# A change to a kernel

A Trainium2 kernel in raw Bass. Each change is traced through the code before it is run; then its result is given, and at the end why.

## The inputs

From the reference program:

~~~python
D_MODEL = 1024
BATCH = 1
SEQ = 256
DEPTH = 2
CHUNK = 64
Q_BLOCK = 128
RMS_EPS = 1e-6
ROPE_THETA = 10000.0
NEG_INF = -1e30
A_HEADS = 16
A_KV_HEADS = 2
A_GROUP = A_HEADS // A_KV_HEADS
A_HEAD_DIM = 64
A_WINDOW = 128
A_WIN_CHUNKS = A_WINDOW // CHUNK
B_HEADS = 8
B_Q_LORA = 384
B_KV_LORA = 256
B_NOPE = 64
B_ROPE = 32
B_V = 64
B_QK = B_NOPE + B_ROPE
D_FF = 4 * D_MODEL
IN_SPLITS = (A_HEADS * A_HEAD_DIM, A_KV_HEADS * A_HEAD_DIM, A_KV_HEADS * A_HEAD_DIM,
             B_Q_LORA, B_KV_LORA + B_ROPE, D_MODEL, D_MODEL)
IN_COLS = sum(IN_SPLITS)
IN_OFFSETS = tuple(int(v) for v in np.cumsum(IN_SPLITS)[:-1])
kernel_name = "hybrid_swa_sink_mla_gated_encoder"
_drawn_inputs = setup_inputs
def setup_inputs(seed: int = 0) -> dict:
    key = jax.random.key(seed)
    ks = jax.random.split(key, 24)
    def w(k, shape, fan_in):
        return jax.random.normal(k, shape, jnp.float32) * fan_in ** -0.5
    def gain(k, n):
        return 1.0 + 0.05 * jax.random.normal(k, (DEPTH, n), jnp.float32)
    x = jax.random.normal(ks[0], (BATCH, SEQ, D_MODEL), jnp.float32)
    positions = jnp.broadcast_to(jnp.arange(SEQ, dtype=jnp.int32)[None, :], (BATCH, SEQ))
    return {
        "x": x,
        "positions": positions,
        "g_mix_pre": gain(ks[1], D_MODEL),
        "g_mix_post": gain(ks[2], D_MODEL),
        "g_mlp_pre": gain(ks[3], D_MODEL),
        "g_mlp_post": gain(ks[4], D_MODEL),
        "w_in": w(ks[5], (DEPTH, D_MODEL, IN_COLS), D_MODEL),
        "b_gate": 0.1 * jax.random.normal(ks[6], (DEPTH, 2, D_MODEL), jnp.float32),
        "sinks": 0.5 * jax.random.normal(ks[7], (DEPTH, A_HEADS), jnp.float32),
        "q_norm": gain(ks[8], B_Q_LORA),
        "kv_norm": gain(ks[9], B_KV_LORA),
        "w_uq": w(ks[10], (DEPTH, B_Q_LORA, B_HEADS * B_QK), B_Q_LORA),
        "w_ukv": w(ks[11], (DEPTH, B_KV_LORA, B_HEADS * (B_NOPE + B_V)), B_KV_LORA),
        "w_oa": w(ks[12], (DEPTH, A_HEADS * A_HEAD_DIM, D_MODEL), A_HEADS * A_HEAD_DIM),
        "w_ob": w(ks[13], (DEPTH, B_HEADS * B_V, D_MODEL), B_HEADS * B_V),
        "w_out": w(ks[14], (DEPTH, D_MODEL, D_MODEL), D_MODEL),
        "w_mlp_in": w(ks[15], (DEPTH, D_MODEL, D_FF), D_MODEL),
        "w_mlp_out": w(ks[16], (DEPTH, D_FF, D_MODEL), D_FF),
    }
def setup_inputs(seed=0):
    import zlib
    import numpy as np
    out = dict(_drawn_inputs(seed))
    spreads = {}
    factors = {'sinks': 8.0}
    for name, (base, spread) in spreads.items():
        noise = np.random.default_rng([zlib.crc32(name.encode()), seed]).standard_normal(out[name].shape)
        drawn = base * np.exp(spread * noise) if base else spread * noise
        out[name] = __import__('jax').numpy.asarray(drawn.astype(out[name].dtype))
    for name, factor in factors.items():
        out[name] = (out[name] * factor).astype(out[name].dtype)
    return out
~~~

## The kernel

This version passes the check below. Parts that the changes do not touch are left out, as marked.

~~~python
from contextlib import ExitStack
import concourse.bass as bass
import numpy as np
from concourse import mybir
F32 = mybir.dt.float32
F32R = mybir.dt.float32r
I32 = mybir.dt.int32
BF16 = mybir.dt.bfloat16
ALU = mybir.AluOpType
ACT = mybir.ActivationFunctionType
AX = mybir.AxisListType.X
P = 128
D = 1024
SEQ = 256
DEPTH = 2
CHUNK = 64
TT = SEQ // P
KD = D // P
EPS = 1e-6
THETA = 10000.0
NEG = -1e30
AH, AKV, AD = 16, 2, 64
AG = AH // AKV
BH, BQL, BKL, BN, BR, BV = 8, 384, 256, 64, 32, 64
BQK = BN + BR
# ... lines 26 to 31 stand in the diff
SCALE_A = AD ** -0.5
SCALE_B = BQK ** -0.5
NCHUNK = SEQ // CHUNK
BK = BQK + NCHUNK
NPAIR = AG // 2
NGAIN = KD + KD + KQ + KV
# ... lines 38 to 44 stand in the diff
NL = len(LOADS)
NP = 2 * NL
RAW = 4
RING = 4
MJ = DFF // COL
L_MLP = 32
L_LOOP = L_MLP + 6
# ... lines 52 to 59 stand in the diff
    return (0, cut) if p % 2 == 0 else (cut, nk)
QUANTA = ([("A", 1, 0, 0, NPAIR), ("A", 0, 0, 0, 8), ("A", 1, 1, NPAIR, NPAIR)]
          + [("A", c, g, NPAIR * g, NPAIR) for g in range(AKV) for c in (2, 3)]
          + [("B", 0, 0, h, 4) for h in (0, 4)] + [("B", 1, 0, h, 2) for h in (0, 2, 4, 6)])
NQ = len(QUANTA)
NA = sum(q[0] == "A" for q in QUANTA)
CONST_STEPS = 10
NROUND = 10
P_STEP = 28
# ... lines 69 to 72 left out
def fill_order():
    out = [("x", t, h) for t in range(TT) for h in range(2)]
    out += [("cq", 0), ("cq", 1), ("angles",), ("ckv",), ("kA",), ("kpe",), ("qpe",)]
# ... lines 76 to 81 left out
FILLS = fill_order()
NF = len(FILLS)
FILL = {name: i for i, name in enumerate(FILLS)}
HI_KINDS = ("x", "cq", "ckv", "mix", "xm", "h")
HI_FILL = {name: i for i, name in enumerate(f for f in FILLS if f[0] in HI_KINDS)}
# ... lines 87 to 93 stand in the diff
SUM_PARTS = [(n, h) for n in SUMS for h in range(2 if n[0] in ("mixpost", "mlppost") else 1)]
NPART = len(SUM_PARTS)
WIDTH = {"x": D, "cq": BQL, "ckv": BKL, "mixpost": D, "xm": D, "mlppost": D}
class Pos:
    def __init__(self, l, j=None):
        self.l, self.j = l, j
    def count(self, per_layer, n, per_j=0):
        value = self.l * per_layer + n
        return value if self.j is None else value + self.j * per_j
class Steps:
    def __init__(self, eng, sem, per_layer=0, per_j=0):
        self.eng, self.sem, self.per_layer, self.per_j, self.n, self.pos = eng, sem, per_layer, per_j, 0, None
# ... lines 106 to 109 left out
def build(nc, x_d, pos_d, g_mix_pre, g_mix_post, g_mlp_pre, g_mlp_post, w_in, b_gate, sinks_d, q_norm,
          kv_norm, w_uq, w_ukv, w_oa, w_ob, w_out, w_mlp_in, w_mlp_out, out_d):
    ctx = ExitStack()
    with ctx:
        def sb(name, shape, dt=F32):
            return ctx.enter_context(nc.sbuf_tensor(name, shape, dt))
        def sem(name):
            return ctx.enter_context(nc.semaphore(name))
        raw = sb("raw", [P, RAW, 4 * COL])
        w_hi = sb("w_hi", [P, RING, 2 * COL], F32R)
        w_lo = sb("w_lo", [P, RING, 2 * COL], F32R)
        s1_both = sb("s1_both", [P, 2, KD, SEQ], F32R)
        s1_hi, s1_lo = s1_both[:, 0], s1_both[:, 1]
        s2_hi = sb("s2_hi", [P, KD, SEQ], F32R)
        s2_lo = sb("s2_lo", [P, KD, SEQ], F32R)
# ... lines 125 to 131 left out
        latent = sb("latent", [P, TT, BQL + BKL + BR])
        k_a = tok[:, 1, COL:D].rearrange("p (t g c) -> p t g c", t=TT, g=AKV)
# ... lines 134 to 139 left out
        qT_b = sb("qT_b", [BK, BH, SEQ])
# ... lines 141 to 159 left out
        gain_rows, gain_rest = post_g[0:DEPTH * KD, 0, 0:P], post_g[0:DEPTH * (NGAIN - KD), 1, 0:P]
# ... lines 161 to 170 left out
        acc = [ctx.enter_context(nc.psum_tensor(f"acc{i}", [P, COL], F32)) for i in range(4)]
        sc = [ctx.enter_context(nc.psum_tensor(f"sc{i}", [P, COL], F32)) for i in range(2)]
        tp = [ctx.enter_context(nc.psum_tensor(f"tp{i}", [P, COL], F32)) for i in range(2)]
        raw_full = [sem(f"raw_full{i}") for i in range(RAW)]
        hi_ready = sem("hi_ready")
        lo_ready = sem("lo_ready")
        piece_used = sem("piece_used")
# ... lines 178 to 181 left out
        x_loaded = [sem(f"x_loaded{t}") for t in range(TT)]
        x_ready = [sem(f"x_ready{t}") for t in range(TT)]
        sums_ready = sem("sums_ready")
        rstd_ready = sem("rstd_ready")
        latent_out = sem("latent_out")
        proj_out = sem("proj_out")
        q_multiplied = sem("q_multiplied")
        angle_rows = sem("angle_rows")
        pool_roped = sem("pool_roped")
# ... lines 191 to 212 left out
        first_loaded = sem("first_loaded")
# ... lines 214 to 216 left out
        rest_loaded = sem("rest_loaded")
# ... lines 218 to 237 left out
        def raw_view(p):
            n, N = p // 2, LOADS[p // 2][2]
            k0, k1 = piece_rows(p)
# ... lines 241 to 247 left out
        def split_view(buf, p):
            k0, k1 = piece_rows(p)
# ... lines 250 to 274 left out
        h_banks = sc + tp
        def q_col(i):
            kind, t, g, h, n = QUANTA[i]
            return t * AKV * NPAIR + h if kind == "A" else TT * AH + t * BH + h
# ... lines 279 to 289 left out
            steps.link(eng.tensor_tensor(tmp, q[:, :, ::-1, :], sn, ALU.mult))
            steps.link(eng.tensor_tensor(q, q, cs, ALU.mult))
            return eng.tensor_tensor(q, q, tmp, ALU.add)
        block = ctx.enter_context(nc.Block())
        @block.sync
# ... lines 295 to 304 stand in the diff
            def load(pos, n, src, wait=True):
                _, nk, N = LOADS[n]
                if wait:
                    raw_free(pos, n)
                sp.dma_start(raw[:, n % RAW, 0:nk * N].rearrange("p (k n) -> p k n", k=nk),
                             src.rearrange("(k p) n -> p k n", p=P)).then_inc(raw_full[n % RAW], 16)
            for l in range(DEPTH):
# ... lines 312 to 318 stand in the diff
                            raw_free(pos, n)
                            for k in range(KQ):
                                sp.dma_start(raw[:, n % RAW, k * BH * (d1 - d0):(k + 1) * BH * (d1 - d0)]
                                             .rearrange("p (h d) -> p h d", h=BH),
                                             heads[:, k, :, d0:d1]).then_inc(raw_full[n % RAW], 16)
                            n += 1
                    for h in range(2):
# ... lines 326 to 339 stand in the diff
                    n += 1
                sp.dma_start(bias_g[:, :], b_gate[l].rearrange("a d -> (a d)").partition_broadcast(P))\
                    .then_inc(bias_loaded, 16)
                for c in range(4):
                    if c == 3:
                        for i, src in enumerate((g_mix_post, g_mlp_post)):
                            sp.dma_start(post_g[:, i, :], src[l].partition_broadcast(P)).then_inc(post_loaded, 16)
                    for h in range(2):
                        load(pos, n, w[h * COL:(h + 1) * COL, C_GATE + c * COL:C_GATE + (c + 1) * COL])
                        n += 1
                for src, h, c in ((w_oa, 0, 0), (w_oa, 1, 0), (w_oa, 0, 1), (w_ob, 0, 0), (w_oa, 1, 1), (w_ob, 0, 1),
                                  (w_out, 0, 0), (w_out, 0, 1), (w_out, 1, 0), (w_out, 1, 1)):
                    load(pos, n, src[l][h * COL:(h + 1) * COL, c * COL:(c + 1) * COL])
                    n += 1
                assert n == L_MLP
                def mlp_in(pos, n, j):
                    for h in range(2):
                        load(pos, n + h, w_mlp_in[l][h * COL:(h + 1) * COL, bass.ts(j, COL)])
                def mlp_out(pos, n, j):
                    for c in range(2):
                        load(pos, n + c, w_mlp_out[l][bass.ts(j, COL), c * COL:(c + 1) * COL])
# ... lines 361 to 363 left out
                with sp.Fori(0, LOOP_J) as j:
# ... lines 365 to 372 left out
            for t in range(TT):
                for c in range(2):
                    sp.wait_ge(x_ready[t], 4 * DEPTH + c + 1)
                    cols = slice(c * COL, (c + 1) * COL)
                    sp.dma_start(out_d[0, t * P:(t + 1) * P, cols], x[:, t, cols]).then_inc(stored[2 * t + c], 16)
            for done in stored:
                sp.wait_ge(done, 16)
        @block.gpsimd
        def _(pool):
# ... lines 382 to 402 left out
            def to_rstd(pos, name):
                c = SUMS[name]
                v = var[:, c:c + 1]
                pool.wait_ge(sums_ready, pos.count(NPART, SUM_PARTS.index((name, 0)) + 1))
                steps.link(g.tensor_tensor(v, sums[:, 0, c:c + 1], norm_k[:, 0], ALU.add))
                if (name, 1) in SUM_PARTS:
                    pool.wait_ge(sums_ready, pos.count(NPART, SUM_PARTS.index((name, 1)) + 1))
                    steps.link(g.tensor_tensor(v, v, sums[:, 1, c:c + 1], ALU.add))
                g.tensor_tensor(rstd[:, c:c + 1], v, norm_k[:, 1], ALU.pow).then_inc(rstd_ready, 1)
            def pool_rope(q, heads, half, t, stride):
                return rope(g, steps, gate_a[:, 1, 0:COL], q, heads, half, t, stride)
# ... lines 414 to 447 left out
            for l in range(DEPTH):
# ... lines 449 to 452 left out
                    to_rstd(pos, ("x", t))
                if l == 0:
                    pool.wait_ge(rstd_ready, TT)
                    chunk_rows(qT_b[BQK:BK, :, :], 0, 0, 1.0, 0.0)
                    chunk_rows(kT_b[BQK:BK, :, :], 1 - NCHUNK, 0, 0.0, NEG)
# ... lines 458 to 464 stand in the diff
                        c = SUMS[(name, t)]
# ... lines 466 to 473 stand in the diff
                    scale = rstd[:, SUMS[("x", t)]:SUMS[("x", t)] + 1].unsqueeze(2).to_broadcast([P, 4, AD // 2])
                    for a, table in enumerate((cost[:, t, :], sint[:, t, 1, :])):
                        ins = g.tensor_tensor(scaled_cs[:, a, t], table.unsqueeze(1).to_broadcast([P, 4, AD // 2]), scale,
# ... lines 477 to 493 stand in the diff
                    pool_rope(qb, BH, BR // 2, t, 2).then_inc(pool_roped, 1)
                    pool.wait_ge(pool_roped, pos.count(6, 2 * POOL_ROPED["qB"] + t + 1))
                pool.wait_ge(bank_done(("kpe",)), bank_turn(pos, ("kpe",)))
                g.tensor_copy(kT_b[BN:BQK, 1:BH, :], kT_b[BN:BQK, 0:1, :].to_broadcast([BR, BH - 1, SEQ]))\
# ... lines 498 to 507 left out
                pool.wait_ge(rstd_ready, pos.count(NSUM, c + 2))
# ... lines 509 to 520 left out
        def _(act):
# ... lines 522 to 530 left out
                s.activation(turns[:, :, :], ang[:, :, :], ACT.Sin, scale=0.5).then_inc(sines, 1)
                act.wait_ge(sines, 2)
                s.activation(neg_m[:, 0:1], turns[:, 0, 0:1], ACT.Exp)
            def hi(pos, upto):
                while state[0] <= upto:
# ... lines 536 to 542 stand in the diff
                    act.wait_ge(piece_used, pos.count(NP, p + 1, 8))
                    src, high = in_order(p, raw_view(p), split_view(w_hi, p))
                    s.copy(high, src).then_inc(hi_ready, 1)
                    state[0] += 1
            def turned_hi(pos, name):
                act.wait_ge(tp_full, pos.count(NF, FILL[name] + 1))
                b, kind = bank(name), name[0]
                if kind == "ckv":
                    for t in range(TT):
                        for k in range(KV):
                            i = 2 * t + k
                            ins = s.activation(s2_hi[:, KQ + k, t * P:(t + 1) * P], b[:, i * P:(i + 1) * P], ACT.Copy,
# ... lines 555 to 557 left out
                h, _, k0, nk, t = stationary(name)
                dst = h[:, k0:k0 + nk, t * P:(t + 1) * P]
                src = b[:, 0:nk * P].rearrange("p (k n) -> p k n", k=nk)
                col = {"x": G_PRE + k0, "xm": G_MLP + k0, "cq": G_QN}.get(kind)
                if col is None:
                    s.activation(dst, src, ACT.Copy, scale=0.5 if kind == "mix" else 1.0).then_inc(tp_hi, 1)
                    return
                for k in range(nk):
                    ins = s.activation(dst[:, k, :], src[:, k, :], ACT.Copy, scale=gain[:, col + k:col + k + 1])
                ins.then_inc(tp_hi, 1)
            def turned_copy(pos, name):
# ... lines 569 to 572 left out
                elif name[0] == "kA":
# ... lines 574 to 583 left out
            def nope_copy(dst, h0, src):
                for odd in range(2):
                    ins = s.copy(dst[0:BN, h0 + odd:h0 + 4:2, :],
                                 src[odd * BN:(odd + 1) * BN, :].rearrange("p (h n) -> p h n", h=2))
                ins.then_inc(proj_out, 1)
            def y_high(pos, yi):
                act.wait_ge(pv_done, pos.count(NQ, YLAST[yi] + 1))
                h, _, k0, nk, t = stationary(("y", yi))
                s.copy(h[:, k0:k0 + nk, t * P:(t + 1) * P], acc[2 + yi % 2][:, :].rearrange("p (k n) -> p k n", k=nk))\
                    .then_inc(y_hi, 1)
            def sum_squares(name, part, src):
                c = SUMS[name]
                scale = rstd2_mean[:, name[1]:name[1] + 1] if name[0] == "mlppost" else WIDTH[name[0]] ** -0.5
                return s.activation(squares[:, name[1], part * COL:part * COL + src.free_size()], src, ACT.Square,
                                    scale=scale, accum_out=sums[:, part, c:c + 1])
            def sum_x(pos, name, at):
                act.wait_ge(x_loaded[name[1]], 16)
                act.wait_ge(x_ready[name[1]], pos.count(4, at))
                sum_squares(name, 0, x[:, name[1], :]).then_inc(sums_ready, 1)
            def rs(name):
                c = SUMS[name]
                return rstd[:, c:c + 1]
            def wait_rstd(pos, name):
                act.wait_ge(rstd_ready, pos.count(NSUM, SUMS[name] + 1))
            def used(pos, p, per_j=8):
                act.wait_ge(piece_used, pos.count(NP, RING + p + 1, per_j))
            def post_sums(pos, name, p, between=None):
                t = name[1]
                for c in range(2):
# ... lines 613 to 616 left out
                    sum_squares(name, c, acc[2 * c + t][:, :]).then_inc(sums_ready, 1)
# ... lines 618 to 629 left out
            def h_hi_of(pos, j, k0, p):
                if p is not None:
                    used(pos, p)
                for b in range(2):
                    act.wait_ge(h_ready, pos.count(TT * MJ, TT * j + b + 1, TT))
                    s.copy(s2_hi[:, k0 + 2 * b:k0 + 2 * b + 2, :], bank_of_h(tok, b)).then_inc(h_hi, 1)
            def exps(pos, i):
# ... lines 637 to 642 left out
                for a in range(n):
                    ins = s.activation(probs[:, i % 2, a * w:(a + 1) * w], sc[i % 2][:, a * w:(a + 1) * w],
# ... lines 645 to 648 left out
            for l in range(DEPTH):
                pos = Pos(l)
                if l == 0:
                    act.wait_ge(gains_now, 1)
                    turned_hi(pos, ("x", 0, 0))
                    hi(pos, 1)
                turned_hi(pos, ("x", 0, 1))
                hi(pos, 3)
# ... lines 657 to 659 left out
                    sum_x(pos, ("x", t), 2)
                hi(pos, 6)
                for t in range(TT):
                    act.wait_ge(latent_out, pos.count(2 * TT, t + 1))
                    sum_squares(("cq", t), 0, latent[:, t, 0:BQL]).then_inc(sums_ready, 1)
# ... lines 665 to 678 stand in the diff
                        s.activation(v_ends[early, 1], v[late], ACT.Copy, scale=rs(("x", t))[late])
                        for half, rows in enumerate((early, late)):
# ... lines 681 to 691 stand in the diff
                hi(pos, 20)
                used(pos, 17)
                for t in range(TT):
                    s.copy(gate_b[:, t, 0:BH * BR], sc[0][:, t * BH * BR:(t + 1) * BH * BR]).then_inc(proj_out, 1)
# ... lines 696 to 702 stand in the diff
                hi(pos, 25)
                turned_copy(pos, ("qpe",))
                hi(pos, 26)
                for c, p in ((0, 25), (1, 27)):
                    hi(pos, p + 3 - c)
                    used(pos, p)
                    nope_copy(kT_b, 4 * c, acc[2 * c])
                    for t in range(TT):
                        ins = s.copy(v_b[:, t, 4 * c * BV:4 * (c + 1) * BV], acc[2 * c + 1][:, t * 4 * BV:(t + 1) * 4 * BV])
                    ins.then_inc(proj_out, 1)
                for r in range(NROUND):
                    for i in (2 * r - 1, 2 * r):
# ... lines 715 to 720 left out
                        if i % 2 == 1:
# ... lines 722 to 724 left out
                            hi(pos, P_STEP + 3 + 2 * r)
# ... lines 726 to 794 left out
        def _(dve):
            v = nc.vector
            steps = Steps(dve, vec_step)
            dve.sem_inc(lo_ready, 2 * RAW)
            for done in tp_done:
                dve.sem_inc(done, 1)
# ... lines 801 to 805 left out
            v.tensor_copy(gain[:, 0:KD], gain_all[:, 0, 0:KD]).then_inc(gains_now, 1)
            made = Steps(dve, angle_step)
            def take_rest():
                dve.wait_ge(rest_turned, 1)
                for c, n in GAINS[1:]:
                    ins = v.tensor_copy(gain_all[:, 0:DEPTH, c:c + n],
                                        sc[1][:, DEPTH * (c - KD):DEPTH * (c - KD + n)]
                                        .rearrange("p (l k) -> p l k", l=DEPTH))
                made.link(ins)
                v.tensor_copy(gain[:, KD:NGAIN], gain_all[:, 0, KD:NGAIN]).then_inc(rest_now, 1)
# ... lines 816 to 834 left out
            def lo(pos, upto):
                while state[0] <= upto:
                    p = state[0]
                    dve.wait_ge(hi_ready, pos.count(NP, p + 1, 8))
                    src, high, low = in_order(p, raw_view(p), split_view(w_hi, p).bitcast(F32), split_view(w_lo, p))
                    v.tensor_tensor(low, src, high, ALU.subtract).then_inc(lo_ready, 1)
                    state[0] += 1
            def turned_lo(pos, name):
# ... lines 843 to 854 left out
                h, low, k0, nk, t = stationary(name)
                dst = low[:, k0:k0 + nk, t * P:(t + 1) * P]
                hiv = h[:, k0:k0 + nk, t * P:(t + 1) * P].bitcast(F32)
                src = b[:, 0:nk * P].rearrange("p (k n) -> p k n", k=nk)
                col = {"x": G_PRE + k0, "xm": G_MLP + k0, "cq": G_QN}.get(kind)
                if kind == "mix":
                    v.scalar_tensor_tensor(out=dst, in0=src, scalar=0.5, in1=hiv, op0=ALU.mult,
                                           op1=ALU.subtract).then_inc(bank_done(name), 1)
                elif col is None:
                    v.tensor_tensor(dst, src, hiv, ALU.subtract).then_inc(bank_done(name), 1)
                else:
                    for k in range(nk):
                        ins = v.scalar_tensor_tensor(out=dst[:, k, :], in0=src[:, k, :],
# ... lines 868 to 870 left out
            def h_lo_of(pos, j, k0):
                for b in range(2):
                    dve.wait_ge(h_hi, pos.count(TT * (MJ - 1), TT * (j - 1) + b + 1, TT))
                    kk = slice(k0 + 2 * b, k0 + 2 * b + 2)
# ... lines 875 to 884 left out
                    ins.then_inc(h_summed, 1)
            def turned_copy(pos, name):
                dve.wait_ge(tp_full, pos.count(NF, FILL[name] + 1))
                i = name[1]
                if i >= 2:
# ... lines 890 to 896 stand in the diff
                        to = slice((a + odd) % 2 * AD, ((a + odd) % 2 + 1) * AD)
                        table = turned_cs[rows, a].rearrange("p (c q) -> p c q", c=NCHUNK).unsqueeze(1)\
                            .to_broadcast([AD, 2, NCHUNK, CHUNK])
                        ins = v.tensor_tensor(qT_a[to, c, :, odd, u].rearrange("p c (x q) -> p x c q", x=2), src[rows], table,
                                              ALU.mult)
                ins.then_inc(q_multiplied, 1)
# ... lines 903 to 912 left out
            def y_low(pos, yi):
                dve.wait_ge(y_hi, pos.count(NY, yi + 1))
                h, low, k0, nk, t = stationary(("y", yi))
                v.tensor_tensor(low[:, k0:k0 + nk, t * P:(t + 1) * P], acc[2 + yi % 2][:, :].rearrange("p (k n) -> p k n", k=nk),
                                h[:, k0:k0 + nk, t * P:(t + 1) * P].bitcast(F32), ALU.subtract).then_inc(y_out, 1)
            def used(pos, p):
                dve.wait_ge(piece_used, pos.count(NP, RING + p + 1))
            def rs(name):
                c = SUMS[name]
                return rstd[:, c:c + 1]
            def wait_rstd(pos, name):
                dve.wait_ge(rstd_ready, pos.count(NSUM, SUMS[name] + 1))
# ... lines 925 to 937 left out
            def gate_logits(pos, c):
                used(pos, P_STEP + 4 * c + 3)
                if c == 0:
                    dve.wait_ge(pool_roped, pos.count(6, 6))
# ... lines 942 to 959 left out
            def update_x(pos, name, which, between=None, before=None):
                t = name[1]
                for c in range(2):
                    if c == 1 and before is not None:
                        before()
                    dve.wait_ge(sums_ready, pos.count(NPART, SUM_PARTS.index((name, c)) + 1))
                    src, dst, gain_row = acc[2 * c + t][:, :], probs[:, c, :], post_g[:, which, c * COL:(c + 1) * COL]
                    if name[0] == "mlppost":
                        ins = v.scalar_tensor_tensor(out=dst, in0=src, scalar=rstd2[:, t:t + 1], in1=gain_row,
                                                     op0=ALU.mult, op1=ALU.mult)
                    else:
                        ins = v.tensor_tensor(dst, src, gain_row, ALU.mult)
# ... lines 972 to 975 left out
                for c in range(2):
                    cols = slice(c * COL, (c + 1) * COL)
                    v.scalar_tensor_tensor(out=x[:, t, cols], in0=probs[:, c, :], scalar=rs(name), in1=x[:, t, cols],
# ... lines 979 to 982 left out
            for l in range(DEPTH):
# ... lines 984 to 986 left out
                if l == 0:
                    dve.wait_ge(gains_now, 1)
                    take_angles()
                    lo(pos, 1)
                    turned(pos, ("x", 0, 0))
                    turned(pos, ("x", 0, 1))
# ... lines 993 to 1009 stand in the diff
                lo(pos, 18)
                dve.wait_ge(sinks_loaded, pos.count(16, 16))
                for x_ in range(2):
                    rows = slice(x_ * CHUNK, (x_ + 1) * CHUNK)
                    v.tensor_scalar(neg_sink[rows, :].rearrange("p (u o) -> p u o", o=2),
                                    sink_in[rows, :].rearrange("p (u x o) -> p u x o", x=2, o=2)[:, :, x_], -1.0, None, ALU.mult)
                turned(pos, ("ckv",))
                lo(pos, 20)
# ... lines 1018 to 1020 left out
                lo(pos, 22)
                multiply_q(pos, 0, 1)
                lo(pos, 26)
                used(pos, 23)
                multiply_q(pos, 1, 0)
                lo(pos, 28)
                multiply_q(pos, 1, 1)
                lo(pos, 30)
# ... lines 1029 to 1109 left out
        def _(pe):
# ... lines 1111 to 1115 left out
            nc.tensor.transpose(sc[0][:, 0:n], gain_rows[:, :], ident[0:n, 0:n]).then_inc(gains_turned, 1)
# ... lines 1117 to 1119 left out
            def turn_rest():
                pe.wait_ge(rest_loaded, 16 * (len(GAINS) - 1))
                n = DEPTH * (NGAIN - KD)
                nc.tensor.transpose(sc[1][:, 0:n], gain_rest[:, :], ident[0:n, 0:n]).then_inc(rest_turned, 1)
            def turn(pos, name, blocks):
                b = bank(name)
                pe.wait_ge(bank_done(name), pos.count(NF // 2, FILL[name] // 2 + 1))
                for i, src in reversed(list(enumerate(blocks))):
                    rows = src.free_size()
                    ins = nc.tensor.transpose(b[0:rows, i * P:(i + 1) * P], src, ident[:, :])
                ins.then_inc(tp_full, 1)
            def turned(pos, name):
                pe.wait_ge(bank_done(name), bank_turn(pos, name))
            def product(pos, p, k0, stat, banks, start=False, stop=False, tiles=(0, 1), release=True, mark=None,
                        free=None, between=None):
                a, b = piece_rows(p)
                N = LOADS[p // 2][2]
                h, low = stat
                pe.wait_ge(lo_ready, pos.count(NP, 2 * RAW + p + 1, 8))
                wh = split_view(w_hi, p).rearrange("p (k n) -> p k n", k=b - a)
                wl = split_view(w_lo, p).rearrange("p (k n) -> p k n", k=b - a)
                for t in tiles:
                    if free is not None:
                        free(t)
                    tk = slice(t * P, (t + 1) * P)
                    for k in range(b - a):
                        kk = k0 + a + k
                        if k == 0 and between is not None:
                            between()
                        mm(banks[t][:, 0:N], h[:, kk, tk], wh[:, k, :], start=(start and k == 0), stop=False)
                        mm(banks[t][:, 0:N], h[:, kk, tk], wl[:, k, :], start=False, stop=False)
                        ins = mm(banks[t][:, 0:N], low[:, kk, tk], wh[:, k, :], start=False,
                                 stop=(stop and k == b - a - 1))
                if release:
                    ins.then_inc(piece_used, 1)
                elif mark is not None:
                    ins.then_inc(mark, 1)
            s1, s2, yb = (s1_hi, s1_lo), (s2_hi, s2_lo), (yb_hi, yb_lo)
            def turn_x(pos, kind, t, halves=(0, 1)):
                for h in halves:
                    pe.wait_ge(x_half if t == 0 and h == 0 else x_loaded[t], 16)
                    pe.wait_ge(x_ready[t], pos.count(4, (2 if kind == "xm" else 0) + h + 1))
                    turn(pos, (kind, t, h), [x[:, t, (4 * h + k) * P:(4 * h + k + 1) * P] for k in range(4)])
            def first_product(pos, p0, kind, turned0=False):
                N = LOADS[p0 // 2][2]
                def part(t, xs, ws, pieces, first=False, last=False, release=False):
                    for i in pieces:
                        w = split_view(ws, p0 + i).rearrange("p (k n) -> p k n", k=2)
                        if ws is w_lo:
                            pe.wait_ge(lo_ready, pos.count(NP, 2 * RAW + p0 + i + 1))
# ... lines 1170 to 1200 left out
            def turned_product(pos, p, banks, free=None, between=None):
                for i in range(4):
                    if i == 2 and between is not None:
                        between()
                    pe.wait_ge(lo_ready, pos.count(NP, 2 * RAW + p + i + 1, 8))
                    wh, wl = (split_view(w, p + i).rearrange("p (k n) -> p k n", k=2) for w in (w_hi, w_lo))
                    for f in range(4):
                        if i == 0 and f % 2 == 0 and free is not None:
                            free(f // 2)
                        out, cols = banks[f // 2][:, (f % 2) * SEQ:(f % 2 + 1) * SEQ], slice(f * P, (f + 1) * P)
                        for k in range(2):
                            kk = 2 * i + k
                            mm(out, wh[:, k, cols], s1_hi[:, kk, :], start=(i == 0 and k == 0 and f % 2 == 0), stop=False)
                            mm(out, wh[:, k, cols], s1_lo[:, kk, :], start=False, stop=False)
                            ins = mm(out, wl[:, k, cols], s1_hi[:, kk, :], start=False, stop=(i == 3 and k == 1 and f % 2 == 1))
                    ins.then_inc(piece_used, 1)
            def turned_piece(pos, p, stat, k0, banks, block, first, last, free=None, release=True):
                h, low = stat
                a, b = piece_rows(p)
                pe.wait_ge(lo_ready, pos.count(NP, 2 * RAW + p + 1))
                wh, wl = (split_view(w, p).rearrange("p (k n) -> p k n", k=b - a) for w in (w_hi, w_lo))
                for f in range(2 * len(banks)):
                    if first and f % 2 == 0 and free is not None:
                        free(f // 2)
                    out = banks[f // 2][:, (f % 2) * SEQ:(f % 2 + 1) * SEQ]
                    for k in range(b - a):
                        kk = k0 + a + k
                        mm(out, block(wh, k, f), h[:, kk, :], start=(first and k == 0 and f % 2 == 0), stop=False)
                        mm(out, block(wh, k, f), low[:, kk, :], start=False, stop=False)
                        ins = mm(out, block(wl, k, f), h[:, kk, :], start=False, stop=(last and k == b - a - 1 and f % 2 == 1))
                if release:
                    ins.then_inc(piece_used, 1)
            def token_piece(pos, p, stat, k0, bank, cols, first, last):
                h, low = stat
                a, b = piece_rows(p)
                pe.wait_ge(lo_ready, pos.count(NP, 2 * RAW + p + 1))
# ... lines 1237 to 1274 left out
            def values_a(pos, i):
# ... lines 1276 to 1286 left out
                else:
                    pt = probsT[:, i % 2, :].rearrange("p (a e x q) -> p e a x q", a=2, e=2, x=2)
                    for odd in range(2):
                        rows = slice(odd * AD, (odd + 1) * AD)
                        ins = mm(outs[g][rows], v_ends[:, c - 1, g, :], pt[:, odd], start=True, stop=True)
                ins.then_inc(pv_done, 1)
            def values(pos, i):
# ... lines 1294 to 1300 left out
                y = acc[2 + yi % 2]
                for pair in range(n // 2):
                    cols = slice((h // 2 + pair) * P, (h // 2 + pair + 1) * P)
                    for b in range(w // P):
                        for odd in range(2):
                            a = 2 * pair + odd
# ... lines 1307 to 1310 left out
            def projected(pos, name):
                return lambda t: pe.wait_ge(proj_out, pos.count(10, 2 * PROJ[name] + t + 1))
            def gate_free(pos, name):
                return lambda t: pe.wait_ge(gated_out, pos.count(16, 2 * GATED[name] + t + 1))
            pair = [acc[0:2], acc[2:4]]
# ... lines 1316 to 1352 stand in the diff
                                     first, last, free=free, release=False)
                        if first:
                            free(1)
                        token_piece(pos, p, s2, KQ, pair[c][1], lambda w, k: w[:, k, 4 * BN:COL], first, last)
                turned(pos, ("kA",))
                pe.wait_ge(consts_ready, CONST_STEPS)
                for r in range(NROUND):
                    for i in (2 * r - 1, 2 * r):
                        if i < 2:
                            pe.wait_ge(q_multiplied, pos.count(4, 3 if r == 0 else 4))
# ... lines 1363 to 1369 left out
                    for i in (2 * r, 2 * r + 1):
                        p, free = P_STEP + i, None
                        if i % 4 == 0 and i < 16:
                            free = projected(pos, "ukv0") if i == 0 else gate_free(pos, f"g{i // 4 - 1}")
                        if i < 16:
                            product(pos, p, 4 * (i % 4 // 2), s1, pair[0], i % 4 == 0, i % 4 == 3, free=free)
                        else:
                            product(pos, p, 4 * (i % 4 // 2), s2, sc, i % 4 == 0, i % 4 == 3)
# ... lines 1378 to 1381 left out
                product(pos, 48, 0, s2, pair[1], True, False)
# ... lines 1383 to 1411 left out
                def mlp_in_wide(pos, p):
                    for i in range(4):
                        pe.wait_ge(lo_ready, pos.count(NP, 2 * RAW + p + i + 1, 8))
# ... lines 1415 to 1466 left out
~~~

## The check

Each version is built for the chip and then run in the instruction-level simulator with its race detector on. The run must end, and the outputs must be finite and agree with the reference within bounds. A version can fail by a data race, a semaphore race, a deadlock, NaN or inf, wrong values, a read of memory that it has not written, or a refusal by the build. The simulator fills memory that was never written with NaN and refuses most reads of bytes that still belong to an earlier tile.

## Change 1, to the kernel above

~~~diff
--- before.py
+++ after.py
@@ -26,6 +26,7 @@
 DFF = 4 * D
 COL = 512
 KQ, KV = BQL // P, BKL // P
+L_PE, L_CKV = BQL, BQL + BR
 C_Q, C_KV, C_CQ = 0, AH * AD, AH * AD + 2 * AKV * AD
 C_CKV = C_CQ + BQL
 C_GATE = C_CKV + BKL + BR
@@ -38,7 +39,7 @@
 G_PRE, G_MLP, G_QN, G_KVN = 0, KD, 2 * KD, 2 * KD + KQ
 GAINS = ((G_PRE, KD), (G_MLP, KD), (G_QN, KQ), (G_KVN, KV))
 LOADS = (
-    [("cq", 4, BQL)] * 2 + [("ckv", 4, BKL + BR)] * 2 + [("kv", 4, 2 * AKV * AD)] * 2
+    [("cqpe", 4, BQL + BR)] * 2 + [("kvc", 2, 2 * AKV * AD + BKL)] * 4
     + [("q", 4, COL)] * 2 + [("uqp", KQ, BH * BR)] + [("uqn", KQ, COL)] + [("q", 4, COL)] * 2 + [("ukv", KV, COL)] * 2
     + [("gate", 4, COL)] * 8 + [("oa", 4, COL)] * 3 + [("ob", 4, COL)] + [("oa", 4, COL)] + [("ob", 4, COL)]
     + [("out", 4, COL)] * 4 + [("mlp", 4, COL)] * 32)
@@ -52,8 +53,9 @@
 LOOP_J = MJ - 3
 assert NL == 64 and LOADS[L_MLP][0] == "mlp" and LOADS[L_MLP - 1][0] == "out"
 def transfers(n):
-    upto = sum(KQ if LOADS[m][0] in ("uqp", "uqn") else 1 for m in range(n % RAW, n + 1, RAW))
-    return upto, sum(KQ if LOADS[m][0] in ("uqp", "uqn") else 1 for m in range(n % RAW, NL, RAW))
+    def parts(m):
+        return {"uqp": KQ, "uqn": KQ, "cqpe": 2, "kvc": 2}.get(LOADS[m][0], 1)
+    return sum(parts(m) for m in range(n % RAW, n + 1, RAW)), sum(parts(m) for m in range(n % RAW, NL, RAW))
 def piece_rows(p):
     nk = LOADS[p // 2][1]
     cut = (nk + 1) // 2
@@ -87,7 +89,7 @@
 NHI = len(HI_FILL)
 assert NF % 2 == 0
 PROJ = {n: i for i, n in enumerate(("kv", "uqp", "uqn", "ukv0", "ukv1"))}
-POOL_ROPED = {n: i for i, n in enumerate(("kA", "kpe", "qB"))}
+POOL_ROPED = {n: i for i, n in enumerate(("kpe", "kA", "qB"))}
 GATED = {n: i for i, n in enumerate(("g0", "g1", "g2", "g3", "oa0", "ob0", "oa1", "ob1"))}
 SUMS = {n: i for i, n in enumerate((s, t) for s in ("x", "cq", "ckv", "mixpost", "xm", "mlppost") for t in range(TT))}
 NSUM = len(SUMS)
@@ -295,10 +297,16 @@
         def _(sp):
             sp.dma_start(gain_rows[:, :], g_mix_pre.rearrange("l (k p) -> (l k) p", p=P)).then_inc(gains_loaded, 16)
             sp.dma_start(x[:, 0, 0:COL], x_d[0, 0:P, 0:COL]).then_inc(x_half, 16)
+            def load_columns(n, l, row0, k0, k1, done, ranges):
+                width, at = LOADS[n][2], 0
+                for c0, N in ranges:
+                    sp.dma_start(raw[:, n % RAW, k0 * width:k1 * width].rearrange("p (k n) -> p k n", k=k1 - k0)[:, :, at:at + N],
+                                 w_in[l][row0 + k0 * P:row0 + k1 * P, c0:c0 + N].rearrange("(k p) n -> p k n", p=P))\
+                        .then_inc(done, 16)
+                    at += N
+            cq_pe = ((C_CQ, BQL), (C_CKV + BKL, BR))
             for k0, k1 in (piece_rows(0), piece_rows(1)):
-                sp.dma_start(raw[:, 0, k0 * BQL:k1 * BQL].rearrange("p (k n) -> p k n", k=k1 - k0),
-                             w_in[0][k0 * P:k1 * P, C_CQ:C_CQ + BQL].rearrange("(k p) n -> p k n", p=P))\
-                    .then_inc(first_loaded if k0 == 0 else raw_full[0], 16)
+                load_columns(0, 0, 0, k0, k1, first_loaded if k0 == 0 else raw_full[0], cq_pe)
             sp.dma_start(x[:, 0, COL:D], x_d[0, 0:P, COL:D]).then_inc(x_loaded[0], 16)
             def raw_free(pos, n):
                 sp.wait_ge(lo_ready, pos.count(NP, 2 * n + 2, 8))
@@ -312,7 +320,22 @@
                 pos = Pos(l)
                 w = w_in[l]
                 n = 0
-                for c0, N in ((C_CQ, BQL), (C_CKV, BKL + BR), (C_KV, 2 * AKV * AD), (0, COL), (COL, COL)):
+                for h in range(2):
+                    if l > 0 or h > 0:
+                        raw_free(pos, n)
+                        load_columns(n, l, h * COL, 0, 4, raw_full[n % RAW], cq_pe)
+                    if l == 0 and h == 1:
+                        sp.dma_start(x[:, 1, :], x_d[0, P:2 * P, :]).then_inc(x_loaded[1], 16)
+                    n += 1
+                for q in range(4):
+                    raw_free(pos, n)
+                    load_columns(n, l, 2 * q * P, 0, 2, raw_full[n % RAW], ((C_KV, 2 * AKV * AD), (C_CKV, BKL)))
+                    if l == 0 and q == 1:
+                        for src, (c, k) in list(zip((g_mix_pre, g_mlp_pre, q_norm, kv_norm), GAINS))[1:]:
+                            sp.dma_start(gain_rest[DEPTH * (c - KD):DEPTH * (c - KD + k), :],
+                                         src.rearrange("l (k p) -> (l k) p", p=P)).then_inc(rest_loaded, 16)
+                    n += 1
+                for c0, N in ((0, COL), (COL, COL)):
                     if n == 8:
                         heads = w_uq[l].rearrange("(k p) (h d) -> p k h d", p=P, h=BH)
                         for d0, d1 in ((BN, BQK), (0, BN)):
@@ -326,14 +349,7 @@
                         if n == 6:
                             raw_free(pos, n)
                             sp.dma_start(sink_in[:, :], sinks_d[l].partition_broadcast(P)).then_inc(sinks_loaded, 16)
-                        if l > 0 or n > 0:
-                            load(pos, n, w[h * COL:(h + 1) * COL, c0:c0 + N], wait=n != 6)
-                        if l == 0 and n == 1:
-                            sp.dma_start(x[:, 1, :], x_d[0, P:2 * P, :]).then_inc(x_loaded[1], 16)
-                        if l == 0 and n == 3:
-                            for src, (c, k) in list(zip((g_mix_pre, g_mlp_pre, q_norm, kv_norm), GAINS))[1:]:
-                                sp.dma_start(gain_rest[DEPTH * (c - KD):DEPTH * (c - KD + k), :],
-                                             src.rearrange("l (k p) -> (l k) p", p=P)).then_inc(rest_loaded, 16)
+                        load(pos, n, w[h * COL:(h + 1) * COL, c0:c0 + N], wait=n != 6)
                         n += 1
                 for c in range(2):
                     load(pos, n, w_ukv[l][:, c * COL:(c + 1) * COL])
@@ -458,7 +474,7 @@
                     for half in range(2):
                         consts.link(g.memset(v_first[half * CHUNK:(half + 1) * CHUNK, :, (1 - half) * AD:(2 - half) * AD], 0.0))
                     assert consts.n == CONST_STEPS
-                for name, c0, N in (("cq", 0, BQL), ("ckv", BQL, BKL)):
+                def scale_latents(name, c0, N):
                     for t in range(TT):
                         to_rstd(pos, (name, t))
                     for t in range(TT):
@@ -466,8 +482,9 @@
                         pool.wait_ge(rstd_ready, pos.count(NSUM, c + 1))
                         rows = latent[:, t, c0:c0 + N]
                         g.tensor_tensor(rows, rows, rstd[:, c:c + 1].to_broadcast([P, N]), ALU.mult).then_inc(latent_scaled, 1)
+                scale_latents("cq", 0, BQL)
                 if l == 0:
-                    pool.wait_ge(rstd_ready, 3 * TT)
+                    pool.wait_ge(rstd_ready, 2 * TT)
                     tables()
                 pool.wait_ge(rstd_ready, pos.count(NSUM, TT))
                 for t in range(TT):
@@ -477,17 +494,18 @@
                                               ALU.mult)
                 ins.then_inc(angle_rows, 1)
                 for t in range(TT):
+                    pool.wait_ge(latent_out, pos.count(2 * TT, t + 1))
+                    kp = latent[:, t, L_PE:L_PE + BR]
+                    pool_rope(kp.rearrange("p (h c d) -> p h c d", h=1, c=2), 1, BR // 2, t, 2).then_inc(pool_roped, 1)
+                    pool.wait_ge(pool_roped, pos.count(6, 2 * POOL_ROPED["kpe"] + t + 1))
+                for t in range(TT):
                     pool.wait_ge(proj_out, pos.count(10, 2 * PROJ["kv"] + t + 1))
                     halves = k_a[:, t, :, :].rearrange("p h (u c d) -> p h u c d", u=2, c=2)
                     steps.link(pool_rope(halves[:, :, 0], AKV, AD // 2, t, 1))
                     g.tensor_copy(halves[:, :, 1, 0], halves[:, :, 0, 1])
                     g.tensor_scalar(halves[:, :, 1, 1], halves[:, :, 0, 0], -1.0, None, ALU.mult).then_inc(pool_roped, 1)
-                    pool.wait_ge(pool_roped, pos.count(6, t + 1))
-                for t in range(TT):
-                    pool.wait_ge(latent_out, pos.count(2 * TT, TT + t + 1))
-                    kp = latent[:, t, BQL + BKL:BQL + BKL + BR]
-                    pool_rope(kp.rearrange("p (h c d) -> p h c d", h=1, c=2), 1, BR // 2, t, 2).then_inc(pool_roped, 1)
-                    pool.wait_ge(pool_roped, pos.count(6, 2 * POOL_ROPED["kpe"] + t + 1))
+                    pool.wait_ge(pool_roped, pos.count(6, 2 * POOL_ROPED["kA"] + t + 1))
+                scale_latents("ckv", L_CKV, BKL)
                 for t in range(TT):
                     pool.wait_ge(proj_out, pos.count(10, 2 * PROJ["uqp"] + t + 1))
                     qb = gate_b[:, t, 0:BH * BR].rearrange("p (h c d) -> p h c d", h=BH, c=2)
@@ -536,7 +554,7 @@
                     p = state[0]
                     n = p // 2
                     if pos.l == 0 and pos.j is None and p == 0:
-                        act.wait_ge(first_loaded, 16)
+                        act.wait_ge(first_loaded, 32)
                     elif p % 2 == 0 or p == 1:
                         loads, in_layer = transfers(n)
                         act.wait_ge(raw_full[n % RAW], pos.count(16 * in_layer, 16 * loads, 16))
@@ -665,14 +683,10 @@
                 hi(pos, 10)
                 if l == 0:
                     take_sines()
-                hi(pos, 11)
-                for t in range(TT):
-                    act.wait_ge(latent_out, pos.count(2 * TT, TT + t + 1))
-                    sum_squares(("ckv", t), 0, latent[:, t, BQL:BQL + BKL]).then_inc(sums_ready, 1)
                 hi(pos, 14)
                 used(pos, 11)
                 for t in range(TT):
-                    v = acc[t][:, AKV * AD:2 * AKV * AD].rearrange("p (g d) -> p g d", g=AKV)
+                    v = acc[2 + t][:, AKV * AD:2 * AKV * AD].rearrange("p (g d) -> p g d", g=AKV)
                     early, late = slice(0, CHUNK), slice(CHUNK, P)
                     s.activation(v_ends[:, 2 * t], v, ACT.Copy, scale=rs(("x", t)))
                     if t == 0:
@@ -681,11 +695,14 @@
                             s.activation(v_first[rows, :, half * AD:(half + 1) * AD], v[early], ACT.Copy, scale=rs(("x", t))[early])
                     else:
                         s.activation(v_ends[late, 1], v[early], ACT.Copy, scale=rs(("x", t))[early])
-                    s.activation(k_a[:, t, :, 0:AD], acc[t][:, 0:AKV * AD].rearrange("p (g d) -> p g d", g=AKV), ACT.Copy,
+                    s.activation(k_a[:, t, :, 0:AD], acc[2 + t][:, 0:AKV * AD].rearrange("p (g d) -> p g d", g=AKV), ACT.Copy,
                                  scale=rs(("x", t))).then_inc(proj_out, 1)
                 act.wait_ge(rest_now, 1)
                 turned_hi(pos, ("cq", 0))
                 turned_hi(pos, ("cq", 1))
+                for t in range(TT):
+                    act.wait_ge(latent_out, pos.count(2 * TT, TT + t + 1))
+                    sum_squares(("ckv", t), 0, latent[:, t, L_CKV:L_CKV + BKL]).then_inc(sums_ready, 1)
                 hi(pos, 18)
                 turned_copy(pos, ("angles",))
                 turned_hi(pos, ("ckv",))
@@ -696,7 +713,7 @@
                 hi(pos, 22)
                 used(pos, 19)
                 for u in range(2):
-                    nope_copy(qT_b, 4 * u, acc[u])
+                    nope_copy(qT_b, 4 * u, acc[2 + u])
                 hi(pos, 23)
                 turned_copy(pos, ("kA",))
                 turned_copy(pos, ("kpe",))
@@ -890,7 +907,7 @@
                     dve.wait_ge(pv_done, pos.count(NQ, i - 1))
                 v.tensor_copy(probsT[:, i % 2, :], bank(name)[:, :]).then_inc(bank_done(name), 1)
             def multiply_q(pos, c, u):
-                src = (acc[2:4], sc)[c][u][:, :].rearrange("p (x c q) -> p x c q", x=2, c=NCHUNK)
+                src = (acc[0:2], sc)[c][u][:, :].rearrange("p (x c q) -> p x c q", x=2, c=NCHUNK)
                 for odd in range(2):
                     rows = slice(odd * AD, (odd + 1) * AD)
                     for a in range(2):
@@ -993,17 +1010,18 @@
                 lo(pos, 3)
                 turned(pos, ("x", 1, 0))
                 turned(pos, ("x", 1, 1))
-                for n0, (c0, N, pair, p) in enumerate(((0, BQL, 0, 3), (BQL, BKL + BR, 1, 7))):
+                for n0, (c0, N, pair, p, at) in enumerate(((0, BQL + BR, 0, 3, 0), (L_CKV, BKL, 1, 11, 2 * AKV * AD))):
+                    if l == 0 and n0 == 1:
+                        lo(pos, 11)
+                        take_rest()
                     lo(pos, p + 3)
                     if n0 == 0:
                         for t in range(TT):
                             wait_rstd(pos, ("x", t))
                     used(pos, p)
                     for t in range(TT):
-                        v.tensor_scalar(latent[:, t, c0:c0 + N], acc[2 * pair + t][:, 0:N], rs(("x", t)), None,
+                        v.tensor_scalar(latent[:, t, c0:c0 + N], acc[2 * pair + t][:, at:at + N], rs(("x", t)), None,
                                         ALU.mult).then_inc(latent_out, 1)
-                    if l == 0 and n0 == 0:
-                        take_rest()
                 lo(pos, 14)
                 turned(pos, ("cq", 0))
                 turned(pos, ("cq", 1))
@@ -1316,37 +1334,38 @@
             for l in range(DEPTH):
                 pos = Pos(l)
                 first_product(pos, 0, "x", turned0=l > 0)
-                for i, p in enumerate(range(4, 8)):
-                    product(pos, p, 4 * (i // 2), s1, pair[1], i == 0, i == 3)
-                    if l == 0 and i == 0:
+                for i, p in enumerate(range(4, 12)):
+                    product(pos, p, 2 * (i // 2), s1, pair[1], i == 0, i == 7)
+                    if l == 0 and i == 4:
                         turn_rest()
                 def latent_free(n):
                     return lambda t: pe.wait_ge(latent_out, pos.count(2 * TT, n * TT + t + 1))
-                for i, p in enumerate(range(8, 12)):
-                    product(pos, p, 4 * (i // 2), s1, pair[0], i == 0, i == 3, free=latent_free(0) if i == 0 else None)
                 for t in range(TT):
                     pe.wait_ge(latent_scaled, pos.count(2 * TT, t + 1))
                     turn(pos, ("cq", t), [latent[:, t, k * P:(k + 1) * P] for k in range(KQ)])
-                turned_product(pos, 12, pair[1], free=latent_free(1))
+                turned_product(pos, 12, pair[0], free=latent_free(0))
                 pe.wait_ge(angle_rows, pos.count(1, 1))
                 turn(pos, ("angles",), [scaled_cs[:, a, t].rearrange("p r i -> p (r i)") for a in range(2) for t in range(TT)])
                 pe.wait_ge(latent_scaled, pos.count(2 * TT, 2 * TT))
-                turn(pos, ("ckv",), [latent[:, t, BQL + k * P:BQL + (k + 1) * P] for t in range(TT) for k in range(KV)])
+                turn(pos, ("ckv",), [latent[:, t, L_CKV + k * P:L_CKV + (k + 1) * P] for t in range(TT) for k in range(KV)])
+                def latents_and_keys(t):
+                    latent_free(1)(t)
+                    projected(pos, "kv")(t)
                 for p in (16, 17):
                     token_piece(pos, p, s2, 0, sc[0], lambda w, k: w[:, k, :], p == 16, p == 17)
                 for p in (18, 19):
-                    turned_piece(pos, p, s2, 0, pair[0], lambda w, k, f: w[:, k, f * P:(f + 1) * P], p == 18, p == 19,
-                                 free=projected(pos, "kv"))
-                pe.wait_ge(pool_roped, pos.count(6, 2 * POOL_ROPED["kpe"] + 2))
+                    turned_piece(pos, p, s2, 0, pair[1], lambda w, k, f: w[:, k, f * P:(f + 1) * P], p == 18, p == 19,
+                                 free=latents_and_keys)
+                pe.wait_ge(pool_roped, pos.count(6, 2 * POOL_ROPED["kA"] + 2))
                 turn(pos, ("kA",), [k_a[:, t, g, :] for g in range(AKV) for t in range(TT)])
-                turn(pos, ("kpe",), [latent[:, t, BQL + BKL:BQL + BKL + BR] for t in range(TT)])
+                turn(pos, ("kpe",), [latent[:, t, L_PE:L_PE + BR] for t in range(TT)])
                 pe.wait_ge(proj_out, pos.count(10, 2 * PROJ["uqp"] + 2))
                 def turn_q_pe():
                     pe.wait_ge(pool_roped, pos.count(6, 2 * POOL_ROPED["qB"] + 2))
                     turn(pos, ("qpe",), [gate_b[:, t, b * P:(b + 1) * P] for b in range(2) for t in range(TT)])
                 turned_product(pos, 20, sc, between=turn_q_pe)
                 turned(pos, ("ckv",))
-                for c, free in enumerate((projected(pos, "uqn"), lambda t: pe.wait_ge(q_multiplied, pos.count(4, t + 1)))):
+                for c, free in enumerate((lambda t: pe.wait_ge(q_multiplied, pos.count(4, t + 1)), projected(pos, "uqn"))):
                     for p in (24 + 2 * c, 25 + 2 * c):
                         first, last = p % 2 == 0, p % 2 == 1
                         turned_piece(pos, p, s2, KQ, pair[c][0:1], lambda w, k, f: w[:, k, f * P:(f + 1) * P],
~~~

### Trace

1. Hunks in order.
- `L_PE, L_CKV` = 384, 416: `latent` becomes cq 0:384, pe 384:416, ckv 416:672.
- `LOADS`: loads 0,1 are "cqpe" (nk 4, N 416); loads 2 to 5 are "kvc" (nk 2, N 512).
- `transfers`: two DMAs for each cqpe and kvc load.
- `POOL_ROPED`: kpe 0, kA 1, qB 2.
- SP: `load_columns`; load 0 as four DMAs on `first_loaded` and `raw_full[0]`; loads 1 to 5 rewritten; `x_loaded[1]` and `rest_loaded` DMAs moved.
- Pool: `scale_latents`; the wait before `tables()` goes from `3 * TT` to `2 * TT`; kpe rope, kA rope, then ckv scaling.
- ACT: `first_loaded` 32; k and v from `acc[2 + t]`; ckv sums moved after `turned_hi(("cq", 1))`; `nope_copy(qT_b)` from `acc[2 + u]`.
- DVE: `multiply_q` reads `acc[0:2]`; latent copies with offset `at`; `take_rest` moved.
- PE: pieces 4 to 11 into `pair[1]`, 12 to 15 into `pair[0]`, 18 and 19 into `pair[1]`; `free` waits swapped.

2. Sizes. Load count 2+4+2+1+1+2+2 = 14, as before, so NL = 64 and `n == L_MLP` hold. Raw slot: 4·416 = 1664 and 2·512 = 1024, within 2048. A cqpe piece is 2·416 = 832 within 1024; a kvc piece has cut (2+1)//2 = 1, one k of 512. Matmul widths 416 and 512 fit a bank. In `product`, `kk = 2*(i//2) + a`: i = 0 gives 0, i = 3 gives 3, i = 7 gives 7, matching load q's rows `2*q*P`, and `start`/`stop` bracket eight pieces.

3. `raw_full` counts. Slot 0 holds loads 0 (2), 4 (2), 8 (3), then singles; slot 1 holds 1 (2), 5 (2), 9 (3); slots 2 and 3 begin with one kvc load (2). In layer 0, rows 0:2 of load 0 put 32 on `first_loaded`, rows 2:4 put 32 on `raw_full[0]`; p = 1 waits `16 * loads` = 32. In layer 1 load 0 gives 32 as well. Can a later load fill a threshold early? Load 4 is issued behind `raw_free`, `lo_ready >= 2*4+2` = 10, which is the seed 8 plus pieces 0 and 1, and those needed the full 32. Load 4 is then awaited at 64, load 8 at 112. Each wait covers all DMAs in flight on its semaphore, as the Trainium skill's "DMA: Bandwidth & Descriptors" demands. The loop step of 16 per j concerns single MLP loads only.

4. Deadlock around `take_rest`? The DVE runs `lo(pos, 11)`, waits `rest_turned`, then `lo(pos, 14)`. `turn_rest` follows piece 8, which needs `lo_ready >= 8+9`, given by `lo(11)`. `lo(11)` needs `hi_ready` 12; `hi` waits `piece_used >= p+1` with a seed implied by `RING + p + 1`, so hi 11 needs piece 7 used, which precedes `turn_rest`. ACT reaches hi 11 through `hi(10)`, `take_sines`, `hi(14)`; the cq sums before need `latent_out` 1,2, issued earlier by the DVE. `rest_loaded` DMAs follow load 3, whose `raw_free` (8) the seed meets. hi 14 needs piece 10, which needs only lo 10. No cycle forms. `sc[1]` is read before `rest_now`, which ACT awaits before `turned_hi(cq)`.

5. Deadlock around the ckv path? DVE `latent_out` 3,4 come after `used(11)` and before `turned(cq)`. ACT sums ckv after `turned_hi(cq,1)`, before `hi(18)`. Pool: kpe rope (`latent_out` 1,2), kA rope (`proj_out` 1,2, issued by ACT before the sums), `scale_latents("ckv")`, giving `latent_scaled` 3,4. PE needs lo 12 to 15 for `turned_product(12)` first: lo 15 needs hi 15 in `hi(18)`, behind ckv sums that wait only on `latent_out`. hi 18 needs piece 14. PE's `turn(ckv)` waits `latent_scaled` 4, which depends on nothing later in PE. Order of `sums_ready` (x, cq, ckv) and of `rstd_ready` is unchanged; ACT waits `latent_out >= TT + t + 1` before each sum.

6. The `tables()` wait. After the cq scaling in layer 0, `rstd_ready` is at 4 = `2 * TT`, the full count issued so far; 6 would now block. `cost` and `sint` are thus written before the kpe rope, as `tables()` still precedes all ropes.

7. Banks `acc[2]`, `acc[3]` hold k 0:128, v 128:256, ckv 256:512. After piece 11, ACT does `used(pos, 11)` and reads `acc[2 + t][:, AKV*AD:2*AKV*AD]` and `[:, 0:AKV*AD]`. DVE does `used(pos, p)` with p = 11 and reads `acc[2 * pair + t][:, at:at + N]`, pair 1, columns 256:512. Same bank, all 128 partitions, two engines. Is there an edge? Both wait `piece_used >= RING + 12`. DVE first runs `lo(pos, 14)`, waiting `hi_ready` 15, which orders it after ACT's hi 14 copy only; ACT's bank reads come after that. ACT's `latent_out` 3,4 wait stands after its bank reads, and `rest_now` is signalled before the DVE's reads and awaited after ACT's. DVE never waits `proj_out` here. Nothing orders the two readers, and both are released by one increment. The Trainium skill's "PSUM — Partial Sum Buffer" states that two engines on one bank and quadrant collide even when both read and the columns are disjoint. Before the change ACT read `acc[0:2]` and DVE `acc[2:4]` at this stage. This is a bank conflict, new in both layers.

8. Later bank reuse. Pieces 12 to 15 write `pair[0]` after `latent_free(0)`, the DVE's cqpe reads; `multiply_q(0,u)` reads `acc[u]`. Pieces 18,19 write `pair[1]` after `latents_and_keys`: `latent_out` 3+t and `proj_out` 1+t, covering both readers. Pieces 24,25 write `pair[0]` after `q_multiplied` t+1; pieces 26,27 write `pair[1]` after `proj_out` 5,6, the `nope_copy` of `acc[2+u]`. Piece 4 writes `pair[1]` without `free` as before; its guard lies in `first_product`, whose lines are left out.

9. Rope counts. kpe gives `pool_roped` 1,2, kA 3,4, qB 5,6; PE waits `2*1+2` = 4 before turning kA and kpe, covering both. The kpe columns 384:416 are written by the DVE's first copy (width 416) before `latent_out` t+1. ACT's cq sum reads 0:384 only, disjoint from the rope. The ckv turn reads 416:544 and 544:672, scaled beforehand.

10. Weighing. Counts, data placement and waits close in steps 2 to 6, 8 and 9. The one fault is step 7: ScalarE and VectorE read `acc[2]` and `acc[3]` with no ordering edge, first in layer 0 right after piece 11. The missing edge holds on every schedule; the values read would be right if the read-read pair were tolerated. The forecast is a PSUM bank conflict reported as a data race.

Verdict before the run: it fails with a data race (chance of passing: 27 in 100).

### Result

The version failed with a data race.

~~~text
PsumBankConflict: PSUM bank conflict (core 0): DVE READ(acc2) and the earlier Activation READ(acc2) both use PSUM bank 2, partitions 0-31, and nothing orders them: the earlier instruction is Activation instruction #45 and engine DVE is only synchronized with Activation instructions through #40.
Prior Instruction I-989 : ACT Activation out=[dt.float32@tok_set+1536:[[2048, 128], [128, 2], [1, 64]]] in=[dt.float32@acc2_set:[[512, 128], [1, 128]], 0, dt.float32@rstd_set:[[12, 128], [1, 1]], 0] func=ActivationFunctionType.Copy  update:S[proj_out]++1
Current Instruction I-2152 : DVE TensorScalarPtr wait:S[piece_used]>=16 out=[dt.float32@latent_set+416:[[1344, 128], [1, 256]]] in=[dt.float32@acc2_set+256:[[512, 128], [1, 256]], dt.float32@rstd_set:[[12, 128], [1, 1]]] op0=AluOpType.mult reverse0=False op1=AluOpType.bypass reverse1=False apply_transpose=False is_tensor_scalar_addr=False is_scalar_tensor_tensor=False is_tensor_tensor_scan=False negate_second_output=False  update:S[latent_out]++1
~~~

## Trying a fix

Step 7 found it. The message's I-989 is ScalarE's `k_a` copy from `acc[2]`; I-2152 is VectorE's latent copy of columns 256:512, released by `piece_used` >= 16, the very `used(pos, 11)` count ScalarE awaits. A repair must make each VectorE read wait for `proj_out`.

~~~diff
--- before.py
+++ after.py
@@ -1021,4 +1021,6 @@
                     used(pos, p)
                     for t in range(TT):
+                        if n0 == 1:
+                            dve.wait_ge(proj_out, pos.count(10, 2 * PROJ["kv"] + t + 1))
                         v.tensor_scalar(latent[:, t, c0:c0 + N], acc[2 * pair + t][:, at:at + N], rs(("x", t)), None,
                                         ALU.mult).then_inc(latent_out, 1)
~~~

`proj_out` t + 1 comes from ScalarE's last read of `acc[2 + t]`, so both banks pass from ScalarE to VectorE, in both layers. No cycle appears: ScalarE's k and v copies precede its wait for `latent_out` 3 and 4, and `lo(pos, 14)` runs before the new wait. The semaphore counts stay as they are. The remaining risk is a fault later in the reordered latent path, which the stopped run could not reach. Chance of passing: 77 in 100.

The patched version passed the check.

The run confirms the cure for both banks in the simulator, in both layers; the patched version was not run on a chip. "A repair must make each VectorE read wait for `proj_out`" is too strong: ScalarE's copies could instead wait for `latent_out` 3 and 4. The order is per bank and no wider than needed.

## Why change 1 failed

The rule is in the Trainium skill's "PSUM — Partial Sum Buffer": two engines that use one bank and quadrant at the same time collide, reads and disjoint columns included; the message reports this pair because nothing orders the two reads. Before the change separate banks protected these reads, ScalarE's in `acc[t]` and VectorE's in `acc[2:4]`. Where the reads overlap on a chip, the run ends with status 1004 and the colliding reads mostly return wrong data (not run here).

The trace in hindsight. Step 7 decided it and holds. Step 10's proviso about a tolerated read-read pair is settled: the simulator refuses it. Steps 4 and 5, free of deadlock, are supported by the patched version, which ran to the end with one wait added per bank. Step 4 inferred the `piece_used` seed from `RING + p + 1` without a printed line. Step 6 relied on `tables()` writing `cost` and `sint`, and step 8 on a guard in `first_product`; the deciding lines of both are left out. No second fault showed.

To carry over. When a change merges projections into one PSUM bank, list every access to that bank, reads included. Where two different engines use the same quadrant of it, require that semaphores order one access after the other, directly or through a chain; a common wait on the producer does not order them, and disjoint columns do not make the order unnecessary.
